# A change to a kernel

A Trainium2 kernel in Tile for eight cores. Each change is traced through the code before it is run; then its result is given, and at the end why.

## The inputs

From the reference program:

~~~python
D_MODEL = 1024
BATCH = 1
SEQ = 512
DEPTH = 1
RWKV_WIDTH = 512
HEAD_DIM = 64
N_HEADS = RWKV_WIDTH // HEAD_DIM
CONV_WIDTH = D_MODEL - RWKV_WIDTH
CONV_KERNEL = 31
CONV_PAD = CONV_KERNEL // 2
DECAY_LORA = 64
ICLR_LORA = 64
GATE_LORA = 160
N_DIR = 2
D_FF = 2816
LN_EPS = 1e-5
GN_EPS = 64e-5
NORM_EPS = 1e-12
DEEPNORM_ALPHA = (2.0 * DEPTH) ** 0.25
DEEPNORM_BETA = (8.0 * DEPTH) ** -0.25
SHIFT_COLS = 3 * RWKV_WIDTH + N_DIR * DECAY_LORA + N_DIR * ICLR_LORA + GATE_LORA
IN_COLS = SHIFT_COLS + 2 * CONV_WIDTH
RWKV_SPLITS = (RWKV_WIDTH, 2 * RWKV_WIDTH, 3 * RWKV_WIDTH,
               3 * RWKV_WIDTH + N_DIR * DECAY_LORA,
               3 * RWKV_WIDTH + N_DIR * DECAY_LORA + N_DIR * ICLR_LORA)
kernel_name = "hybrid_rwkv7_conformer_conv_deepnorm_encoder"
~~~

The reference program's inputs, by name, type and shape, before any split over the cores:

~~~text
x: bfloat16 [1, 512, 1024]
ffn1_w_in: bfloat16 [1, 1024, 5632]
ffn1_w_out: bfloat16 [1, 2816, 1024]
w_in: bfloat16 [1, 1024, 2976]
mu_prev: bfloat16 [1, 1952]
mu_next: bfloat16 [1, 1952]
w0: bfloat16 [1, 2, 512]
w2: bfloat16 [1, 2, 64, 512]
a0: bfloat16 [1, 2, 512]
a2: bfloat16 [1, 2, 64, 512]
g2: bfloat16 [1, 160, 512]
k_k: bfloat16 [1, 512]
k_a: bfloat16 [1, 512]
r_k: bfloat16 [1, 8, 64]
lnx_g: bfloat16 [1, 512]
lnx_b: bfloat16 [1, 512]
conv_dw: bfloat16 [1, 31, 512]
conv_b: bfloat16 [1, 512]
conv_ln_g: bfloat16 [1, 512]
conv_ln_b: bfloat16 [1, 512]
w_out: bfloat16 [1, 1024, 1024]
ffn2_w_in: bfloat16 [1, 1024, 5632]
ffn2_w_out: bfloat16 [1, 2816, 1024]
ln1_g: bfloat16 [1, 1024]
ln1_b: bfloat16 [1, 1024]
ln2_g: bfloat16 [1, 1024]
ln2_b: bfloat16 [1, 1024]
ln3_g: bfloat16 [1, 1024]
ln3_b: bfloat16 [1, 1024]
~~~

## The kernel

This version passes the check below. Parts that the changes do not touch are left out, as marked.

~~~python
import math
import concourse.bass as bass
from concourse import mybir, masks
F32 = mybir.dt.float32
BF = mybir.dt.bfloat16
I32 = mybir.dt.int32
ACT = mybir.ActivationFunctionType
OP = mybir.AluOpType
GROUP = [list(range(8))]
CORES = ("core_a", "core_b", "hbm")
ALPHA = 2.0 ** 0.25
S = math.exp(-0.5)
# ... lines 13 to 30 left out
class Kernel:
    def __init__(self, tc, ins, outs, pool, psum):
        self.tc, self.nc, self.ins, self.outs = tc, tc.nc, ins, outs
        self.pool, self.psum = pool, psum
        self.n = 0
    def sb(self, shape, dtype=BF, name=None, tag=None, bufs=1):
        self.n += 1
        name = (name or "t") + "_%d" % self.n
        if tag:
            return self.pool.tile(shape, dtype, name=name, tag=tag, bufs=bufs)
        return self.pool.tile(shape, dtype, name=name)
    def ps(self, shape, dtype=F32, tag="g", bufs=4):
        self.n += 1
        return self.psum.tile(shape, dtype, name="%s_%d" % (self.lab, self.n), tag=tag, bufs=bufs)
    lab = "p"
    wps = None
    def warm(self, n, cols=512):
        if self.wps is None:
            self.wps = self.psum.tile([128, 512], F32, name="warm", tag="warm", bufs=1)
        for _ in range(n):
            self.mm(self.wps[:, 0:cols], self.ident[:], self.ident[:].unsqueeze(1).broadcast_to([128, cols // 128, 128]))
    def mm(self, out, lhsT, rhs, start=True, stop=True, check=True):
        return self.nc.tensor.matmul(out, lhsT, rhs, start=start, stop=stop, skip_group_check=not check)
    def evac(self, eng, out, in_):
        if eng == "v":
            return self.nc.vector.tensor_copy(out, in_)
        return self.nc.scalar.copy(out, in_)
    def consts(self):
# ... lines 59 to 62 left out
        self.it = self.sb([128, 2, 64], I32, "iota")
        g.iota(self.it[:, 0, :], pattern=[[1, 64]], base=0, channel_multiplier=0)
        g.iota(self.it[:, 1, :], pattern=[[0, 64]], base=0, channel_multiplier=1)
        self.half = self.sb([128, 128], BF, "half")
        v.tensor_scalar(self.half[:], self.ident[:], 0.5, None, OP.mult)
        self.ones = self.sb([128, 128], BF, "ones")
        v.memset(self.ones[:], 1.0 / 1024.0)
        self.E = self.sb([128, 2, 64], BF, "E")
# ... lines 71 to 76 stand in the diff
        for t, c in ((self.bd1, 1.0), (self.bd64, 1.0 / 64.0), (self.bd512, 1.0 / 512.0)):
            v.memset(t[:], 0.0)
            v.memset(t[0:64, 0:64], c)
            v.memset(t[64:128, 64:128], c)
        self.onerow = self.sb([1, 128], BF, "onerow")
        v.memset(self.onerow[:], 1.0)
    def wkv_consts(self):
        v = self.nc.vector
        t, p = self.it[:, 0, :], self.it[:, 1, :]
        x = self.sb([128, 2, 64], I32, "xor")
        v.tensor_scalar(p, p, 63, None, OP.bitwise_and)
        v.tensor_tensor(x[:, 0, :], t, p, OP.bitwise_xor)
        v.tensor_tensor(x[:, 1, :], t, p, OP.subtract)
        tri = {}
        for nm, op in (("up_s", OP.is_gt), ("up_i", OP.is_ge), ("lo_s", OP.is_lt), ("lo_i", OP.is_le)):
            tri[nm] = self.sb([128, 64], BF, nm)
            v.tensor_scalar(tri[nm][:], x[:, 1, :], 0, None, op)
        self.tri = ((tri["up_i"], tri["up_s"], tri["lo_s"]), (tri["lo_i"], tri["lo_s"], tri["up_s"]))
        self.mpos, self.mneg = self.sb([128, 2, 64], BF, "mpos"), self.sb([128, 2, 64], BF, "mneg")
        self.mrev = self.sb([128, 64], BF, "mrev")
        for sl, a, i, b in ((slice(0, 64), "up_s", "up_i", "lo_s"), (slice(64, 128), "lo_s", "lo_i", "up_s")):
            v.tensor_copy(self.mpos[sl, 0, :], tri[a][sl])
            v.tensor_copy(self.mpos[sl, 1, :], tri[i][sl])
            v.tensor_scalar(self.mrev[sl], tri[b][sl], -1.0, None, OP.mult)
        v.tensor_scalar(self.mneg[:], self.mpos[:], -1.0, None, OP.mult)
        self.lvl = []
        for l in range(6):
            off = self.sb([128, 64], BF, "off%d" % l)
            xs = self.sb([128, 64], I32, "xsh", tag="xsh", bufs=2)
            v.tensor_scalar(xs[:], x[:, 0, :], l, None, OP.arith_shift_right)
            v.tensor_scalar(off[:], xs[:], 1, None, OP.is_equal)
            self.lvl.append(off)
        self.m2 = self.sb([128, 64], BF, "m2")
        v.tensor_tensor(self.m2[:], self.lvl[0][:], self.mrev[:], OP.mult)
# ... lines 111 to 127 left out
    def load_params(self):
        nc, ins, pid = self.nc, self.ins, self.pid
        P = self.sb([128, 128], BF, "P")
        nc.vector.memset(P[:], 0.0)
        row = [0]
        self.row = {}
# ... lines 134 to 141 left out
        for nm in ("ln1_g", "ln1_b"):
# ... lines 143 to 145 left out
        for nm, src in (("mpl", "mu_prev"), ("mnl", "mu_next")):
# ... lines 147 to 149 left out
        for nm in ("k_k", "k_a", "lnx_g", "lnx_b", "conv_b"):
# ... lines 151 to 155 left out
        for nm in ("conv_ln_g", "conv_ln_b"):
            put(nm, dup(ins[nm][0].rearrange("(m c) -> m c", c=64)), 8)
        for nm in ("ln2_g", "ln2_b", "ln3_g", "ln3_b"):
# ... lines 159 to 163 left out
    def load_params_dyn(self):
        r = self.row["mp_r"]
        for i, nm in enumerate(("mu_prev", "mu_next")):
            src = self.ins[nm][0, bass.ds(self.pid * 64, 1088)].rearrange("(j c) -> j c", c=64)[0:17:8]
# ... lines 168 to 174 left out
        self.prm = self.sb([128, 128], F32, "prm")
        nc.vector.tensor_copy(self.prm[:], pt[:, 0:128])
    def col(self, name, i=0, sl=slice(0, 128)):
        r = self.row[name] + i
        return self.prm[sl, r:r + 1]
    def derived(self):
# ... lines 181 to 194 left out
        cl = self.sb([128, 4], F32, "cl")
# ... lines 196 to 231 left out
    def load_mixer(self):
        nc, ins, pid = self.nc, self.ins, self.pid
# ... lines 234 to 246 left out
        for d in range(2):
            sl = slice(64 * d, 64 * d + 64)
            nc.gpsimd.dma_start(out=self.w2bd[sl, sl], in_=ins["w2"][0, d])
# ... lines 250 to 254 left out
    def after(self, dma, anchor):
        self.tc.add_manual_dep(dma.ins, anchor.ins.name,
                               mybir.DependencyInfo(mybir.DependencyClass.Sync, mybir.DependencyReason.DATA), reason="pace")
    def load_wout(self, anchor):
        self.wo = self.sb([128, 16, 1024], BF, "wo")
        src = self.ins["w_out"][0].rearrange("(r c) f -> c r f", c=64)
        for t in (1, 0):
            for h in range(2):
                for q in range(2):
                    r0 = t * 8 + q * 4
                    d = self.nc.sync.dma_start(out=self.wo[64 * h:64 * h + 64, r0:r0 + 4, :], in_=src[:, r0:r0 + 4, :])
                    self.after(d, anchor)
    def up_tile_bank(self):
        self.lab = "up"
        return self.ps([128, 2, 256], F32, tag="up", bufs=3)
    def up_mm(self, bank, w, j, k, xk):
        for g in range(2):
            self.mm(bank[0:HID[j], g, :], w[:, k, g, 128 * j:128 * j + HID[j]], xk,
                    start=(k == 0 and g == 0), stop=(k == 7 and g == 1), check=False)
    def swiglu(self, bank, hT, j):
        n = HID[j]
# ... lines 276 to 282 stand in the diff
            for i in range(2):
                m = 2 * m2 + i
# ... lines 285 to 291 stand in the diff
        with tc.collective(replica_groups=GROUP, shared_outs=[d for d, _, _ in pairs], sems=len(pairs)) as cc:
            incs = [cc.remote_dma_broadcast_einops(d, s, remote_sem=sem, **kw) for (d, s, kw), sem in zip(pairs, cc.sems)]
            for (d, _, _), sem, inc in zip(pairs, cc.sems, incs):
                cc.wait_inc(sem, inc, acquire=[d])
    def a2a(self, recv, send):
        self.bcast([(recv, send, dict(rearrange="R p S f -> S p R f"))])
    def sum8(self, recv):
        self.lab = "sum"
        z = self.ps([128, 256])
        for r in range(8):
            self.mm(z[:], self.half[:], recv[:, r, :], start=(r == 0), stop=(r == 7))
        return z
    def residual(self, zps, xo, n):
        v = self.nc.vector
        zz = self.sb([128, 8, 2, n], BF, "zz", tag="zz%d" % n, bufs=1 + (n == 32))
        v.scalar_tensor_tensor(zz[:, :, 0, :], xo, ALPHA, zps, OP.mult, OP.add)
        v.tensor_tensor(zz[:, :, 1, :], zz[:, :, 0, :], zz[:, :, 0, :], OP.mult)
        return zz
    def stats(self, zz, n):
        self.lab = "st"
        st = self.ps([128, 2, n])
        for m in range(8):
            self.mm(st[:], self.ones[:], zz[:, m], start=(m == 0), stop=(m == 7))
        return st
    def rstd(self, st, n, eps):
        v, s = self.nc.vector, self.nc.scalar
        var = self.sb([128, n], F32, "var", tag="var%d" % n, bufs=2)
        s.activation(var[:], st[:, 0, :], ACT.Square)
        v.tensor_tensor(var[:], st[:, 1, :], var[:], OP.subtract)
        v.tensor_scalar(var[:], var[:], 0.0, eps, OP.max, OP.add)
        s.activation(var[:], var[:], ACT.Ln)
        s.activation(var[:], var[:], ACT.Exp, scale=-0.5)
        return var
    def newton(self, var, n, parts=128, floor=1e-12):
        v = self.nc.vector
        if parts == 128:
# ... lines 328 to 347 stand in the diff
        v = self.nc.vector
        rs = self.rstd(st, n, 1e-5)
        zc = self.sb([128, 8, n], BF, "zc", tag="zc%d" % n, bufs=1 + (n == 32))
        v.tensor_tensor(zc[:], zz[:, :, 0, :], st[:, 0, :].unsqueeze(1).broadcast_to([128, 8, n]), OP.subtract)
        G, B = gains
        for f in range(0, n, 32):
            v.tensor_tensor(zc[:, :, f:f + 32], zc[:, :, f:f + 32], G[:], OP.mult)
        v.tensor_tensor(zc[:], zc[:], rs[:].unsqueeze(1).broadcast_to([128, 8, n]), OP.mult)
        for i, f in enumerate(range(0, n, 32)):
            v.tensor_tensor(out[i], zc[:, :, f:f + 32], B[:], OP.add)
    def run(self):
        tc = self.tc
        E = mybir.EngineType
        with tc.manual_schedule(engines={E.PE, E.Activation, E.DVE, E.SP}):
            self.body()
    def body(self):
        nc, ins, tc = self.nc, self.ins, self.tc
        x = ins["x"][0]
        self.xs = xs = self.sb([128, 4, 1024], BF, "x", tag="x")
        xq = lambda q: nc.sync.dma_start(out=xs[:, :, 256 * q:256 * q + 256],
# ... lines 368 to 379 stand in the diff
        w1, d1 = next(ld)
        xo_tok = self.sb([128, 8, 4, 32], BF, "xo_tok", tag="lall", bufs=2)[0:64].rearrange("p a b c -> p (a b c)")
        for h in range(2):
            nc.sync.dma_start(out=xo_tok[32 * h:32 * h + 32, :], in_=x[bass.ds(self.pid * 32 + 256 * h, 32), :])
        self.load_params_dyn()
        self.load_mixer()
# ... lines 386 to 403 stand in the diff
            b = self.up_tile_bank()
            for k in range(8):
                self.up_mm(b, w, j, k, xk(k))
            self.swiglu(b, h, j)
        x1k = lambda k: xT[1][:, k, :]
        up1(0, x1k, w1, h1)
# ... lines 410 to 424 stand in the diff
        nc.scalar.copy(x_own[:].rearrange("p m h f -> p (m h f)"), tp[:, 0:512])
        self.x1 = [self.sb([128, 8, 32], BF, "x1") for _ in range(2)]
        self.x1a = [self.sb([128, 8, 8, 32], BF, "x1a", tag="xa", bufs=2) for _ in range(2)]
        lraw = [self.sb([128, 4, 32], BF, "lraw") for _ in range(2)]
        lall = [self.sb([128, 8, 4, 32], BF, "lall", tag="lall", bufs=2) for _ in range(2)]
        rep = dict(repeat="R p f -> S p R f")
        fl3 = lambda t: t[:].rearrange("p r m f -> p r (m f)")
        fl2 = lambda t: t[:].rearrange("p m f -> p (m f)")
        def ln1_head(h):
            z = self.sum8(recv[h])
            return self.residual(z[:].rearrange("p (m f) -> p m f", m=8), x_own[:, :, h, :], 32)
        def ln1_tail(h, zz):
            st = self.stats(zz, 32)
            self.norm(zz, st, 32, self.gains[1], [self.x1[h][:]])
        def ln1_lora(h):
            lp = self.ps([128, 4, 32])
            for j, n in enumerate((128, 128, 128, 32)):
                for k in range(8):
                    self.mm(lp[0:n, j, :], self.wl[:, k, 128 * j:128 * j + n], self.x1[h][:, k, :], start=(k == 0), stop=(k == 7))
            nc.vector.tensor_copy(lraw[h][:, 0:3, :], lp[:, 0:3, :])
            nc.vector.tensor_copy(lraw[h][0:32, 3, :], lp[0:32, 3, :])
            return [(fl3(self.x1a[h]), fl2(self.x1[h]), rep), (fl3(lall[h]), fl2(lraw[h]), rep)]
        nc.gpsimd.memset(lraw[0][:, 3, :], 0.0)
        nc.gpsimd.memset(lraw[1][:, 3, :], 0.0)
# ... lines 449 to 494 stand in the diff
        w2, d2 = r
        def filler():
            self.project(1, (4,))
# ... lines 498 to 505 stand in the diff
            yield from wa
# ... lines 507 to 513 stand in the diff
                    live.remove(q)
            if next(fl, 0) == 0:
# ... lines 516 to 543 stand in the diff
        for j in range(3):
            up1(j, xk[0], w2, hh[0])
# ... lines 546 to 554 stand in the diff
        def ln3_norm(h, zz):
            st = self.stats(zz, 32)
            y = self.sb([128, 8, 32], BF, "y3")
            self.norm(zz, st, 32, self.gains[3], [y[:]])
            return y
        def ln3_out(h, y):
            tp = self.ps([128, 1024], BF)
# ... lines 562 to 567 left out
        def store(h):
            o = self.outs[0][0]
            for a in range(4):
# ... lines 571 to 584 stand in the diff
        self.warm(8)
        self.bcast([ln3_out(1, y)])
        store(1)
    th = None
    def mixer_buffers(self):
        g = self.nc.gpsimd
        self.raw = [self.sb([128, 516], BF, "raw") for _ in range(3)]
# ... lines 592 to 600 left out
    def project(self, h, js):
        self.lab = "pj"
        nc = self.nc
        if 4 in js:
            self.th = self.sb([128, 256], BF, "th")
        th = self.th
        for j in js:
            p = self.ps([128, 256])
            for k in range(8):
                self.anchor = self.mm(p[:], self.wm[:, k, j, :, :].rearrange("p a c -> p (a c)"), self.x1a[h][:, :, k, :],
                                      start=(k == 0), stop=(k == 7))
            o = 256 * h
            if j == 4:
                nc.scalar.activation(th[:], p[:], ACT.Tanh, scale=0.5)
            elif j == 3:
                nc.vector.scalar_tensor_tensor(self.u[0:64, o + 15:o + 271], th[0:64], 1.0, p[0:64], OP.add, OP.mult)
                nc.vector.scalar_tensor_tensor(self.u[64:128, o + 14:o + 270], th[64:128], 1.0, p[64:128], OP.add, OP.mult)
            else:
                nc.vector.tensor_copy(self.raw[j][0:64, o + 1:o + 257], p[0:64])
                nc.scalar.copy(self.raw[j][64:128, o + 2:o + 258], p[64:128])
# ... lines 621 to 624 left out
    def shift(self, j):
        p = self.ps([128, 512])
# ... lines 627 to 629 left out
    def lshift(self, j, n, mats):
        p = self.ps([128, 512])
# ... lines 632 to 634 left out
    def chunk_tiles(self):
        sb = self.sb
        self.GR = ((0, 192), (192, 512))
        self.SUB = ((0, 1, 2), (3, 4, 5), (6, 7))
        self.vt = [sb([128, len(ns), 64], BF, "vt") for ns in self.SUB]
        self.XS = [sb([128, 64], BF, "XS") for _ in range(8)]
# ... lines 641 to 644 left out
        self.vb = [sb([128, b - a], BF, "vb") for a, b in self.GR]
        self.vfull = sb([128, 256], BF, "vfull")
        self.gate = sb([128, 256], BF, "gate")
        self.bon = sb([128, 256], F32, "bon")
        self.ab, self.ak, self.MX, self.GT, self.H, self.R = ([None] * 8 for _ in range(6))
    def prep(self, gi):
        nc = self.nc
        v, s, g = nc.vector, nc.scalar, nc.gpsimd
        D = (slice(0, 64), slice(64, 128))
        sb = self.sb
# ... lines 655 to 661 stand in the diff
            for i, off in enumerate((1, 0, 2)):
                self.mm(p[0:n], mats[0:n, i, :], self.lora[0:n, j, off + c0:off + c1], start=(i == 0), stop=(i == 2))
            return p
        def sh(j):
            p = self.ps([128, w])
# ... lines 667 to 670 left out
        wd = T("wd")
        s.activation(wd, p[:], ACT.Tanh)
        yield
        sig = sb([64, nch, 128], BF, "sig")
        for i0 in range(0, nch, 4):
            n = min(4, nch - i0)
            lw = self.ps([64, n, 128])
            for i in range(n):
                self.mm(lw[:, i, :], wd[:, 64 * (i0 + i):64 * (i0 + i) + 64], self.w2bd[:], start=True, stop=False)
                self.mm(lw[:, i, :], self.onerow[:, 0:64], self.w0row[:], start=False, stop=True)
            s.activation(sig[:, i0:i0 + n, :], lw[:], ACT.Tanh, scale=0.5)
        v.tensor_scalar(sig[:], sig[:], 0.5, 0.5, OP.mult, OP.add)
        yield
        kp = sh(1)
        sq, kraw, kb = T("sq"), T("kraw"), T("kb")
        s.activation(sq, kp[:], ACT.Square, scale=self.nkk[:])
        v.tensor_scalar(kraw, kp[:], self.nkk[:], None, OP.mult)
        v.tensor_copy(kb, kp[:])
        yield
        ex = [self.ps([128, w]) for _ in range(3)]
# ... lines 691 to 709 left out
        ath = T("ath")
# ... lines 711 to 714 left out
        nkk, nka, a, ka, kd = (T(n) for n in ("nkk", "nka", "a", "ka", "kd"))
# ... lines 716 to 722 left out
        rb = T("rb")
        s.copy(rb, rp[:])
        vp = sh(2)
        vb = self.vb[gi]
# ... lines 727 to 729 left out
        be, kap, beh, kah = (T(n) for n in ("be", "kap", "beh", "kah"))
# ... lines 731 to 736 left out
        g.tensor_tensor(self.rkd[:, c0:c1], rb, kd, OP.mult)
        self.grp = dict(ar=ar, be=be, kap=kap, beh=beh, kah=kah, e_in=e_in, vb=vb, c0=c0)
        if gi == 0:
            g.tensor_copy(self.vfull[0:64, 0:192], vb[0:64, :])
        else:
            g.tensor_copy(self.vfull[0:64, 192:256], vb[0:64, 0:64])
            g.tensor_copy(self.vfull[64:128, :], vb[64:128, 64:320])
    def gates(self):
        self.lab = "gate"
        nc = self.nc
        v, s = nc.vector, nc.scalar
        D = (slice(0, 64), slice(64, 128))
        gd = self.sb([128, 8, 256], BF, "gd", tag="xT", bufs=2)[:].rearrange("p a b -> p (a b)")[:, 0:1024].rearrange("p (a b) -> p a b", a=2)
        for half, (j, n) in enumerate(((2, 128), (3, 32))):
            p = self.ps([128, 512])
            for i, off in enumerate((1, 0, 2)):
                self.mm(p[0:n], self.dl[j][0:n, i, :], self.lora[0:n, j, off:off + 512], start=(i == 0), stop=(i == 2))
            s.activation(gd[0:n, half, :], p[0:n], ACT.Tanh, scale=0.5)
            v.tensor_scalar(gd[0:n, half, :], gd[0:n, half, :], 1.0, None, OP.add)
        yield
        gp = self.ps([128, 256])
# ... lines 758 to 760 left out
        s.copy(self.gate[:], gp[:])
        yield
    def bonus(self):
        self.lab = "bon"
        nc = self.nc
        v = nc.vector
        D = (slice(0, 64), slice(64, 128))
        bp = self.ps([128, 256])
        for h in range(2):
# ... lines 770 to 775 stand in the diff
        s = self.nc.scalar
        D = (slice(0, 64), slice(64, 128))
        cp = self.ps([128, 256], tag="up", bufs=3)
        for j0 in range(0, 16, 4):
            for j in range(j0, j0 + 4):
                for h in range(2):
                    self.mm(cp[D[h]], self.dwd[:, j, :], self.u[:, 256 * h + 2 * j:256 * h + 2 * j + 256], start=(j == 0), stop=(j == 15))
            yield
        csend, self.crecv = self.sb([128, 256], BF, "csend"), self.sb([128, 8, 32], BF, "crecv")
        s.activation(csend[:], cp[:], ACT.Identity, bias=self.col("conv_b"))
        self.a2a(self.crecv[:], csend[:].rearrange("p (s f) -> p s f", f=32))
        yield
    def wkv(self, si, gr, e0, e1):
        nc = self.nc
        v, s, g = nc.vector, nc.scalar, nc.gpsimd
        D = (slice(0, 64), slice(64, 128))
        sb = self.sb
        ns = self.SUB[si]
        N = len(ns)
        ar = gr["ar"]
        o = ns[0] - gr["c0"] // 64
        ch = lambda t, d, i: t[D[d], 64 * (o + i):64 * (o + i) + 64]
        E0 = self.E[:, 0, :]
        bN = lambda t: t.unsqueeze(1).broadcast_to([128, N, 64])
# ... lines 800 to 806 stand in the diff
        f2 = lambda ap: ap.rearrange("p a t -> p (a t)")
        for dst, src, msk in ((ab, gr["be"], self.mneg), (ak, gr["kap"], self.mpos)):
            p = self.ps([128, N, 128])
            for i, d in pairs:
                self.mm(p[D[d], i, :], ch(src, d, i), f2(ar[D[d], o + i]))
            v.tensor_tensor(dst[:].rearrange("p n a t -> p n (a t)"), p[:],
                            f2(msk[:]).unsqueeze(1).broadcast_to([128, N, 128]), OP.mult)
            if dst is ab:
                p = self.ps([128, N, 64])
                for i, d in pairs:
                    self.mm(p[D[d], i, :], ar[D[d], o + i, 0, :], ch(gr["be"], d, i))
                M, MT = t64("M"), t64("MT")
                v.tensor_tensor(M, p[:], bN(self.m2[:]), OP.mult)
                v.tensor_tensor(M, M, bN(E0), OP.add)
                LT = ab[:, :, 0, :]
                v.tensor_tensor(MT, LT, bN(self.lvl[0][:]), OP.mult)
                v.tensor_tensor(MT, MT, bN(E0), OP.add)
                lt = [None] + [t64("lt") for _ in range(5)]
                for l in range(1, 6):
                    (v if l == 1 else g).tensor_tensor(lt[l], LT, bN(self.lvl[l][:]), OP.mult)
# ... lines 827 to 833 stand in the diff
        def side():
            for dst, src, idn in todo:
                p = self.ps([128, N, 64])
                for i, d in pairs:
                    self.mm(p[D[d], i, :], src(i, d), idn[D[d]])
                s.copy(dst, p[:])
                yield
            p = self.ps([128, N, 64])
            for i, d in pairs:
                self.mm(p[D[d], i, :], ak[D[d], i, 0, :], vt[D[d], i, :])
            s.copy(X[:, :, 1, :], p[:])
            yield
        sd = side()
        for l in range(1, 6):
            Tm = t64("T")
            p = self.ps([128, N, 64])
            for i, d in pairs:
                self.mm(p[D[d], i, :], lt[l][D[d], i, :], M[D[d], i, :])
            self.evac(e0, Tm, p[:])
            next(sd, None)
            yield
            if l < 5:
                p = self.ps([128, N, 64])
# ... lines 857 to 859 left out
                v.tensor_tensor(M2, p[:], M, OP.add)
                M = M2
            pt = self.ps([128, N, 64])
            for i, d in pairs:
                self.mm(pt[D[d], i, :], Tm[D[d], i, :], MT[D[d], i, :], start=True, stop=False)
                self.mm(pt[D[d], i, :], E0[D[d]], MT[D[d], i, :], start=False, stop=True)
# ... lines 866 to 869 left out
        for _ in sd:
# ... lines 871 to 888 left out
        for i, d in pairs:
            self.mm(p[D[d], i, :], bt[D[d], i, :], MX[D[d], i, 1, :], start=True, stop=False)
            self.mm(p[D[d], i, :], kt[D[d], i, :], vt[D[d], i, :], start=False, stop=True)
        s.copy(H, p[:])
        p = self.ps([128, N, 64])
        for i, d in pairs:
            self.mm(p[D[d], i, :], MX[D[d], i, 0, :], ab[D[d], i, 1, :])
        v.tensor_tensor(R, p[:], ar[:, o:o + N, 1, :], OP.add)
# ... lines 897 to 899 left out
        yield
    def step(self, d, n, to):
        self.lab = "stp"
        sl = (slice(0, 64), slice(64, 128))[d]
        p = self.ps([128, 64], tag=("up", "g")[d], bufs=(3, 4)[d])
        self.mm(p[sl], self.E[sl, 0, :], self.H[n][sl], start=True, stop=False)
        self.mm(p[sl], self.GT[n][sl], self.XS[n][sl], start=False, stop=True)
        self.evac("va"[d], self.XS[to][sl], p[sl])
    def rwkv_out(self, cl):
# ... lines 909 to 911 left out
        D = (slice(0, 64), slice(64, 128))
        sb = self.sb
        Y = self.ps([128, 4, 64], tag="up", bufs=3)
        for i in range(7):
# ... lines 916 to 918 left out
            if i == 0:
                for n in range(8):
                    o = Y[D[n // 4], n % 4, :]
                    vt = [self.vt[k][:, n - ns[0], :] for k, ns in enumerate(self.SUB) if n in ns][0]
                    self.mm(o, self.MX[n], self.ab[n], start=(n % 4 == 0), stop=False, check=False)
# ... lines 924 to 959 stand in the diff
        v, s = nc.vector, nc.scalar
        sb = self.sb
        crecv = self.crecv
# ... lines 963 to 980 stand in the diff
        D = (slice(0, 64), slice(64, 128))
        if t == 1:
            self.mix = [self.ps([128, 8, 32], tag="up", bufs=3) for _ in range(2)]
        for m in range(8):
            for r in range(8):
                for h in range(2):
                    first = t == 1 and m == 0 and r == 0
                    last = t == 0 and m == 7 and r == 7
                    self.mm(self.mix[h][:, m, :], self.wo[D[h], 8 * t + r, 128 * m:128 * m + 128], src[D[h], r, :],
                            start=first, stop=last, check=False)
def kernel(tc, ins, outs):
    with tc.sbuf_pool(name="sbuf", bufs=1) as pool, tc.psum_pool(name="psum", bufs=1) as psum:
        Kernel(tc, ins, outs, pool, psum).run()
~~~

## The check

Each version is built for the chip and then run in the instruction-level simulator with its race detector on. The run must end, and the outputs must be finite and agree with the reference within bounds. A version can fail by a data race, a semaphore race, a deadlock, NaN or inf, wrong values, a read of memory that it has not written, or a refusal by the build. The simulator fills memory that was never written with NaN and refuses most reads of bytes that still belong to an earlier tile. Tile gives a tile its slot at its first write; tiles of one tag take their slots in the order in which the code first writes them, while other ready work may be reordered; a deadlock over slots is found when the kernel is built. The race detector takes semaphore waits and drains, with what follows from them, as order. Queue order serves between TensorE's matmuls and transposes, except in the row-tile case below; on another engine it does not order a compute instruction's write after an earlier compute instruction's read, whatever the distance. It also counts as data races, when nothing orders them, two engines on one PSUM bank and 32-partition quadrant, reads included; two matmuls from different row tiles of one tiling mode into one bank and quadrant; and two Pool instructions in which different Q7 cores both read or both write the same 16 partitions, the cores being counted from each operand's start partition. A wait on an engine's compute instruction covers its earlier compute instructions. Most reads of SBUF or PSUM bytes last written under another tensor's name are refused, padding included.

## Change 1, to the kernel above

~~~diff
--- before.py
+++ after.py
@@ -71,6 +71,8 @@
         v.tensor_tensor(
             self.E[:], self.ident[:, 0:64].unsqueeze(1).broadcast_to([128, 2, 64]),
             self.ident[:, 64:128].unsqueeze(1).broadcast_to([128, 2, 64]), OP.add)
+        self.cen = self.sb([128, 64], BF, "cen")
+        v.tensor_scalar(self.cen[:], self.E[:, 0, :], -1.0 / 64.0, None, OP.add)
         self.nE = self.sb([128, 64], BF, "nE")
         v.tensor_scalar(self.nE[:], self.E[:, 0, :], -1.0, None, OP.mult)
         self.bd1, self.bd64, self.bd512 = (self.sb([128, 128], BF, n) for n in ("bd1", "bd64", "bd512"))
@@ -276,7 +278,7 @@
         sg = self.sb([128, 256], BF, "sg", tag="sg", bufs=2)
         self.nc.scalar.activation(sg[0:n], bank[0:n, 0, :], ACT.Silu)
         self.nc.vector.tensor_tensor(hT[0:n, j, :], bank[0:n, 1, :], sg[0:n], OP.mult)
-    def down(self, hT, d, send, ms):
+    def down(self, hT, d, send, ms, engs="va"):
         self.lab = "dn"
         for m2 in ms:
             bank = self.ps([128, 2, 256])
@@ -285,7 +287,7 @@
                 for j in range(3):
                     self.mm(bank[:, i, :], d[0:HID[j], j, 128 * m:128 * m + 128], hT[0:HID[j], j, :],
                             start=(j == 0), stop=(j == 2))
-            self.evac("va"[m2 % 2], send[:, :, 2 * m2:2 * m2 + 2, :].rearrange("p s m f -> p m s f"),
+            self.evac(engs[m2 % 2], send[:, :, 2 * m2:2 * m2 + 2, :].rearrange("p s m f -> p m s f"),
                       bank[:].rearrange("p m (s f) -> p m s f", s=8))
     def bcast(self, pairs):
         tc = self.tc
@@ -328,20 +330,23 @@
             v.tensor_scalar(var[:], var[:], floor, None, OP.max)
         y = self.sb([parts, n], F32, "rs")
         t = self.sb([parts, n], F32, "rt")
-        v.tensor_scalar(y[:].bitcast(I32), var[:].bitcast(I32), 1, None, OP.arith_shift_right)
-        v.tensor_scalar(y[:].bitcast(I32), y[:].bitcast(I32), -1, 0x5F3759DF, OP.mult, OP.add)
-        for _ in range(3):
+        v.tensor_scalar(y[:].bitcast(I32), var[:].bitcast(I32), -0.5, 0x5F3759DF, OP.mult, OP.add)
+        for _ in range(2):
             v.tensor_tensor(t[:], y[:], y[:], OP.mult)
             v.scalar_tensor_tensor(t[:], var[:], -0.5, t[:], OP.mult, OP.mult)
             v.scalar_tensor_tensor(y[:], t[:], 1.5, y[:], OP.add, OP.mult)
         return y
-    def gain_tiles(self, ln):
+    def gain_tiles(self, ln, half=False):
         g = self.nc.gpsimd
         out = []
         for nm in ("_g", "_b"):
             t = self.sb([128, 8, 32], BF, ln + nm)
             r = self.row[ln + nm]
-            g.tensor_copy(t[:], self.prm[:, r:r + 8].unsqueeze(2).broadcast_to([128, 8, 32]))
+            src = self.prm[:, r:r + 8].unsqueeze(2).broadcast_to([128, 8, 32])
+            if half:
+                g.tensor_scalar(t[:], src, 0.5, None, OP.mult)
+            else:
+                g.tensor_copy(t[:], src)
             out.append(t)
         return out
     def norm(self, zz, st, n, gains, out):
@@ -368,12 +373,14 @@
                                          in_=x[:, 256 * q:256 * q + 256].rearrange("(t p) f -> p t f", p=128))
         nc.scalar.preload_act_table(ACT.Silu)
         xq(0)
+        xq(1)
         self.pid = nc.sync.partition_id()
         self.consts()
         self.load_params()
         ld = self.load_ffn(1, 4)
         next(ld)
-        for q in range(1, 4):
+        next(ld)
+        for q in range(2, 4):
             next(ld)
             xq(q)
         next(ld)
@@ -386,18 +393,22 @@
         self.warm(12, 256)
         xT = [self.sb([128, 8, 256], BF, "xT", tag="xT", bufs=2) for _ in range(2)]
         banks = [self.up_tile_bank() for _ in range(3)]
-        for q in range(4):
+        def xt(q):
             for k in (2 * q, 2 * q + 1):
                 tp = self.ps([128, 1024], BF)
                 for t in range(4):
                     nc.tensor.transpose(tp[:, 128 * t:128 * t + 128], xs[:, t, 128 * k:128 * k + 128], self.ident[:])
                 nc.vector.tensor_copy(xT[0][:, k, :], tp[:, 0:256])
                 nc.scalar.copy(xT[1][:, k, :], tp[:, 256:512])
+        xt(0)
+        for q in range(4):
             for k in (2 * q, 2 * q + 1):
                 for j in range(3):
                     self.up_mm(banks[j], w1, j, k, xT[0][:, k, :])
+                if q < 3 and k == 2 * q:
+                    xt(q + 1)
         x_own = self.sb([128, 8, 2, 32], BF, "x_own")
-        h0, h1 = (self.sb([128, 3, 256], BF, "hT") for _ in range(2))
+        h0, h1 = (self.sb([128, 3, 256], BF, "hT", tag="hT", bufs=2) for _ in range(2))
         for j in range(3):
             self.swiglu(banks[j], h0, j)
         def up1(j, xk, w, h):
@@ -410,15 +421,17 @@
         send = [self.sb([128, 8, 8, 32], BF, "send", tag="send", bufs=2) for _ in range(2)]
         recv = [self.sb([128, 8, 256], BF, "recv", tag="recv", bufs=2) for _ in range(2)]
         flat = lambda t: t[:].rearrange("p s m f -> p s (m f)")
-        self.wkv_consts()
         self.down(h0, d1, send[0], range(4))
         self.a2a(recv[0][:], flat(send[0]))
         self.params_transpose()
         up1(1, x1k, w1, h1)
-        self.derived()
+        self.wkv_consts()
         up1(2, x1k, w1, h1)
         nc.scalar.preload_act_table_set("natural_log_exp_and_others")
         self.gains = {i: self.gain_tiles("ln%d" % i) for i in (1, 2, 3)}
+        self.gains["c"] = self.gain_tiles("conv_ln", True)
+        self.gneps = self.sb([128, 1], F32, "gneps")
+        nc.gpsimd.memset(self.gneps[:], 64e-5)
         tp = self.ps([128, 1024], BF)
         for m in range(8):
             nc.tensor.transpose(tp[:, 64 * m:64 * m + 64], xo_tok[:, 128 * m:128 * m + 128], self.ident[0:64, 0:64])
@@ -449,46 +462,46 @@
         self.mixer_buffers()
         self.chunk_tiles()
         zz = ln1_head(0)
-        self.down(h1, d1, send[1], range(2))
+        self.down(h1, d1, send[1], range(2), "aa")
         ln1_tail(0, zz)
-        self.down(h1, d1, send[1], range(2, 4))
-        self.warm(4)
+        self.down(h1, d1, send[1], range(2, 4), "aa")
+        self.warm(2)
         self.bcast([(recv[1][:], flat(send[1]), dict(rearrange="R p S f -> S p R f"))] + ln1_lora(0))
+        self.derived()
+        self.warm(6)
+        zz = ln1_head(1)
+        self.project(0, (1,))
+        ln1_tail(1, zz)
         self.conv_taps()
-        self.warm(8)
-        self.project(0, (1, 0))
-        zz = ln1_head(1)
-        self.project(0, (2,))
-        ln1_tail(1, zz)
+        self.project(0, (0, 2))
+        self.bcast(ln1_lora(1))
         nc.scalar.preload_act_table_set("exp_and_others")
-        self.project(0, (4, 3))
         self.lora_in(0, lall[0])
         pa = self.prep(0)
         next(pa)
-        self.bcast(ln1_lora(1))
-        for _ in pa:
-            pass
-        wa = self.wkv(0, self.grp, "v", "a")
-        for _ in range(5):
-            next(wa)
-            self.warm(1)
+        self.project(0, (4,))
+        next(pa)
+        self.project(0, (3,))
+        next(pa)
+        next(pa)
+        pb = self.prep(1)
         self.lora_in(1, lall[1])
-        pb = self.prep(1)
-        def proj_b():
-            next(pb)
-            self.project(1, (1,))
-            yield
-            next(pb)
-            self.project(1, (0,))
-            yield
-            next(pb)
-            self.project(1, (2,))
-            self.load_wout(self.anchor)
-            yield
-            for _ in pb:
-                yield
-        for _ in proj_b():
-            next(wa, None)
+        self.project(1, (1,))
+        next(pa)
+        next(pb)
+        self.project(1, (0,))
+        next(pa, None)
+        next(pb)
+        self.project(1, (2,))
+        self.load_wout(self.anchor)
+        ga = self.grp
+        next(pb)
+        wa = self.wkv(0, ga, "v", "a")
+        next(pb)
+        next(wa)
+        next(pb)
+        next(wa)
+        next(pb, None)
         ld = self.load_ffn(2, 2)
         for r in ld:
             pass
@@ -498,8 +511,8 @@
             yield
             self.project(1, (3,))
             yield
+            yield from self.conv()
             yield from self.gates()
-            yield from self.conv()
             yield from self.bonus()
         fl = filler()
         def first():
@@ -507,7 +520,7 @@
             for i in range(3):
                 self.step(0, i, i + 1)
                 yield
-        live = [first(), self.wkv(1, self.grp, "v", "a"), self.wkv(2, self.grp, "a", "a")]
+        live = [first(), self.wkv(1, self.grp, "a", "a"), self.wkv(2, self.grp, "a", "a")]
         while live:
             for q in list(live):
                 if next(q, 0) == 0:
@@ -516,28 +529,24 @@
                 self.warm(1)
         for _ in fl:
             pass
-        cl = self.conv_ln()
-        self.rwkv_out(cl)
-        yc = self.yc
-        self.out_proj(1, yc)
-        self.warm(8)
+        self.rwkv_out(self.conv_ln())
         self.out_proj(0, self.yrecv)
         x2 = [self.sb([128, 8, 32], BF, "x2") for _ in range(2)]
         x2a = [self.sb([128, 8, 8, 32], BF, "x2a", tag="xa", bufs=2) for _ in range(2)]
-        zz = self.sb([128, 8, 2, 64], BF, "zz2", tag="zz64")
+        zz = [self.residual(self.mix[h][:], self.x1[h][:], 32) for h in range(2)]
+        self.warm(3)
+        st = []
         for h in range(2):
-            f = slice(32 * h, 32 * h + 32)
-            nc.vector.scalar_tensor_tensor(zz[:, :, 0, f], self.x1[h][:], ALPHA, self.mix[h][:], OP.mult, OP.add)
-        nc.vector.tensor_tensor(zz[:, :, 1, :], zz[:, :, 0, :], zz[:, :, 0, :], OP.mult)
-        self.warm(4)
-        st = self.stats(zz, 64)
-        self.norm(zz, st, 64, self.gains[2], [x2[0][:], x2[1][:]])
+            st.append(self.stats(zz[h], 32))
+            self.warm(1)
+        for h in range(2):
+            self.norm(zz[h], st[h], 32, self.gains[2], [x2[h][:]])
         nc.scalar.preload_act_table(ACT.Silu)
         self.bcast([(fl3(x2a[h]), fl2(x2[h]), rep) for h in range(2)])
-        self.warm(22)
+        self.warm(15)
         send = [self.sb([128, 8, 8, 32], BF, "send", tag="send", bufs=2) for _ in range(2)]
         recv = [self.sb([128, 8, 256], BF, "recv", tag="recv", bufs=2) for _ in range(2)]
-        hh = [self.sb([128, 3, 256], BF, "hT") for _ in range(2)]
+        hh = [self.sb([128, 3, 256], BF, "hT", tag="hT", bufs=2) for _ in range(2)]
         xk = [lambda k, h=h: x2a[h][:, :, k, :] for h in range(2)]
         fin = [self.sb([128, 256], BF, "fin") for _ in range(2)]
         fina = [self.sb([128, 8, 256], BF, "fina", tag="xT", bufs=2) for _ in range(2)]
@@ -546,9 +555,6 @@
         up1(0, xk[1], w2, hh[1])
         self.down(hh[0], d2, send[0], range(4))
         self.a2a(recv[0][:], flat(send[0]))
-        up1(1, xk[1], w2, hh[1])
-        up1(2, xk[1], w2, hh[1])
-        nc.scalar.preload_act_table_set("natural_log_exp_and_others")
         def ln3_head(h):
             z = self.sum8(recv[h])
             return self.residual(z[:].rearrange("p (m f) -> p m f", m=8), x2[h][:], 32)
@@ -571,14 +577,16 @@
                 eng = (nc.sync, nc.scalar)[a % 2]
                 eng.dma_start(out=o[256 * h:256 * h + 256, 256 * a:256 * a + 256].rearrange("(r f) c -> f r c", f=32),
                               in_=fina[h][32 * a:32 * a + 32, :, :])
+        up1(1, xk[1], w2, hh[1])
         zz = ln3_head(0)
-        self.down(hh[1], d2, send[1], range(2))
+        up1(2, xk[1], w2, hh[1])
+        nc.scalar.preload_act_table_set("natural_log_exp_and_others")
         y = ln3_norm(0, zz)
-        self.down(hh[1], d2, send[1], range(2, 4))
+        self.down(hh[1], d2, send[1], range(4), "aa")
         pair = ln3_out(0, y)
         self.bcast([(recv[1][:], flat(send[1]), dict(rearrange="R p S f -> S p R f")), pair])
         store(0)
-        self.warm(12)
+        self.warm(7)
         zz = ln3_head(1)
         self.warm(3)
         y = ln3_norm(1, zz)
@@ -655,7 +663,8 @@
         c0, c1 = self.GR[gi]
         w = c1 - c0
         nch = w // 64
-        T = lambda name, dt=BF: sb([128, 320], dt, name, tag="p_" + name)[:, 0:w]
+        alias = dict(rb="wd", ath="sq", be="kraw", beh="kb", kap="a", kah="ka")
+        T = lambda name: sb([128, w], BF, name, tag="p%d_%s" % (gi, alias.get(name, name)))[:]
         TT = lambda o, a_, b_: v.tensor_tensor(o, a_, b_, OP.mult)
         def lsh(j, n, mats):
             p = self.ps([128, w])
@@ -770,6 +779,8 @@
             self.mm(bp[D[h]], self.rkb[:], self.rkd[:, 256 * h:256 * h + 256])
         v.tensor_tensor(self.bon[:], bp[:], self.vfull[:], OP.mult)
         v.tensor_scalar(self.bon[:], self.bon[:], self.col("lnx_b"), None, OP.add)
+        v.tensor_tensor(self.bon[:], self.bon[:], self.gate[:], OP.mult)
+        v.tensor_scalar(self.gate[:], self.gate[:], self.col("lnx_g"), None, OP.mult)
         yield
     def conv(self):
         self.lab = "cv"
@@ -800,7 +811,7 @@
         bufs = dict(M=2, MT=2, T=2, lt=5)
         def t64(name):
             if name in bufs:
-                return sb([128, 3, 64], BF, name, tag="%s_%d" % (name, si % 2), bufs=bufs[name])[:, 0:N]
+                return sb([128, N, 64], BF, name, tag="%s_%d" % (name, si), bufs=bufs[name])[:]
             return sb([128, N, 64], BF, name)[:]
         pairs = [(i, d) for i in range(N) for d in range(2)]
         ab, ak = sb([128, N, 2, 64], BF, "ab"), sb([128, N, 2, 64], BF, "ak")
@@ -827,7 +838,7 @@
         yield
         X = sb([128, N, 2, 64], BF, "X")
         bt, kt, vt = t64("bt"), t64("kt"), self.vt[si]
-        todo = [(vt[:], lambda i, d: ch(gr["vb"], d, i), E0),
+        todo = [(vt[:], lambda i, d: ch(gr["vb"], d, i), self.cen[:]),
                 (X[:, :, 0, :], lambda i, d: ar[D[d], o + i, 0, :], E0),
                 (bt, lambda i, d: ch(gr["beh"], d, i), self.nE[:]),
                 (kt, lambda i, d: ch(gr["kah"], d, i), E0)]
@@ -924,36 +935,30 @@
                     self.mm(o, vt, self.ak[n], start=False, stop=False, check=False)
             else:
                 self.warm(1, 256)
+            next(cl, None)
+            next(cl, None)
+            next(cl, None)
+        for _ in cl:
+            pass
         nc.scalar.preload_act_table_set("natural_log_exp_and_others")
         for n in (3, 4, 2, 5, 1, 6, 0, 7):
             self.mm(Y[D[n // 4], n % 4, :], self.XS[n][:], self.R[n], start=False, stop=(n in (0, 7)), check=False)
-        yy = sb([128, 2, 256], BF, "yy")
+        y2, yg = sb([128, 256], BF, "y2"), sb([128, 256], F32, "yg")
         yf = Y[:].rearrange("p n t -> p (n t)")
-        v.tensor_copy(yy[:, 0, :], yf)
-        v.tensor_tensor(yy[:, 1, :], yy[:, 0, :], yy[:, 0, :], OP.mult)
+        s.activation(y2[:], yf, ACT.Square)
+        v.tensor_tensor(yg[:], yf, self.gate[:], OP.mult)
+        self.warm(1)
+        st = self.ps([128, 256])
+        self.mm(st[:], self.bd64[:], y2[:])
+        var = sb([128, 256], F32, "gv")
+        s.activation(var[:], st[:], ACT.Ln, bias=self.gneps[:])
+        s.activation(var[:], var[:], ACT.Exp, scale=-0.5)
+        v.tensor_tensor(yg[:], yg[:], var[:], OP.mult)
+        ysend, self.yrecv = sb([128, 256], BF, "ysend"), sb([128, 8, 32], BF, "yrecv")
+        v.tensor_tensor(ysend[:], yg[:], self.bon[:], OP.add)
+        self.a2a(self.yrecv[:], ysend[:].rearrange("p (s f) -> p s f", f=32))
+        self.out_proj(1, self.yc)
         self.warm(2)
-        st = self.ps([128, 2, 256])
-        self.mm(st[:].rearrange("p a b -> p (a b)"), self.bd64[:], yy[:].rearrange("p a b -> p (a b)"))
-        msq, var = sb([128, 256], F32, "gm"), sb([128, 256], F32, "gv")
-        s.activation(msq[:], st[:, 0, :], ACT.Square)
-        yn = sb([128, 256], F32, "yn")
-        v.tensor_tensor(yn[:], yy[:, 0, :], st[:, 0, :], OP.subtract)
-        v.tensor_tensor(var[:], st[:, 1, :], msq[:], OP.subtract)
-        v.tensor_scalar(var[:], var[:], 0.0, 64e-5, OP.max, OP.add)
-        s.activation(var[:], var[:], ACT.Ln)
-        s.activation(var[:], var[:], ACT.Exp, scale=-0.5)
-        v.tensor_scalar(yn[:], yn[:], self.col("lnx_g"), None, OP.mult)
-        v.tensor_tensor(yn[:], yn[:], var[:], OP.mult)
-        v.tensor_tensor(yn[:], yn[:], self.bon[:], OP.add)
-        ysend, self.yrecv = sb([128, 256], BF, "ysend"), sb([128, 8, 32], BF, "yrecv")
-        v.tensor_tensor(ysend[:], yn[:], self.gate[:], OP.mult)
-        self.a2a(self.yrecv[:], ysend[:].rearrange("p (s f) -> p s f", f=32))
-        for _ in cl:
-            self.warm(2)
-        self.yc = sb([128, 8, 32], BF, "yc")
-        nc.scalar.preload_act_table(ACT.Silu)
-        s.activation(self.yc[:], self.czc[:], ACT.Silu)
-        nc.scalar.preload_act_table_set("natural_log_exp_and_others")
     def conv_ln(self):
         self.lab = "cln"
         nc = self.nc
@@ -963,18 +968,42 @@
         cz = sb([128, 8, 2, 32], BF, "cz")
         v.tensor_copy(cz[:, :, 0, :], crecv[:])
         v.tensor_tensor(cz[:, :, 1, :], crecv[:], crecv[:], OP.mult)
-        st = self.ps([128, 2, 32])
+        yield
+        st = self.ps([128, 2, 32], tag="up", bufs=3)
         for r in range(8):
             self.mm(st[:], self.bd512[:], cz[:, r], start=(r == 0), stop=(r == 7))
         yield
-        rs = self.rstd(st, 32, 1e-5)
-        zc = sb([128, 8, 32], F32, "czc")
-        v.tensor_tensor(zc[:], crecv[:], st[:, 0, :].unsqueeze(1).broadcast_to([128, 8, 32]), OP.subtract)
-        v.tensor_tensor(zc[:], zc[:], rs[:].unsqueeze(1).broadcast_to([128, 8, 32]), OP.mult)
-        g8 = lambda nm: self.prm[:, self.row[nm]:self.row[nm] + 8].unsqueeze(2).broadcast_to([128, 8, 32])
-        v.tensor_tensor(zc[:], zc[:], g8("conv_ln_g"), OP.mult)
-        v.tensor_tensor(zc[:], zc[:], g8("conv_ln_b"), OP.add)
-        self.czc = zc
+        mean, var = sb([128, 32], F32, "cmean"), sb([128, 32], F32, "cvar")
+        v.tensor_copy(mean[:], st[:, 0, :])
+        v.tensor_tensor(var[:], mean[:], mean[:], OP.mult)
+        yield
+        v.tensor_tensor(var[:], st[:, 1, :], var[:], OP.subtract)
+        v.tensor_scalar(var[:], var[:], 0.0, 1e-5, OP.max, OP.add)
+        yield
+        y, t = sb([128, 32], F32, "crs"), sb([128, 32], F32, "crt")
+        v.tensor_scalar(y[:].bitcast(I32), var[:].bitcast(I32), -0.5, 0x5F3759DF, OP.mult, OP.add)
+        zc = sb([128, 8, 32], BF, "czc")
+        b = lambda t: t[:].unsqueeze(1).broadcast_to([128, 8, 32])
+        v.tensor_tensor(zc[:], crecv[:], b(mean), OP.subtract)
+        yield
+        for _ in range(2):
+            v.tensor_tensor(t[:], y[:], y[:], OP.mult)
+            yield
+            v.scalar_tensor_tensor(t[:], var[:], -0.5, t[:], OP.mult, OP.mult)
+            yield
+            v.scalar_tensor_tensor(y[:], t[:], 1.5, y[:], OP.add, OP.mult)
+            yield
+        G, B = self.gains["c"]
+        v.tensor_tensor(zc[:], zc[:], b(y), OP.mult)
+        yield
+        v.tensor_tensor(zc[:], zc[:], G[:], OP.mult)
+        v.tensor_tensor(zc[:], zc[:], B[:], OP.add)
+        yield
+        th = sb([128, 8, 32], BF, "cth")
+        s.activation(th[:], zc[:], ACT.Tanh)
+        yield
+        self.yc = sb([128, 8, 32], BF, "yc")
+        v.scalar_tensor_tensor(self.yc[:], th[:], 1.0, zc[:], OP.add, OP.mult)
         yield
     def out_proj(self, t, src):
         self.lab = "op"
~~~

### Trace

1. Diff in order.
 - `consts`: adds `cen` [128,64] BF.
 - `down`: `engs` argument.
 - `newton`: -0.5 seed, two rounds.
 - `gain_tiles`: `half`.
 - Loads: `xq(1)` earlier; `xt` pipelined.
 - `hT` becomes a tag with 2 slots.
 - `wkv_consts` and `derived` moved; `gains["c"]` and `gneps` added.
 - Middle schedule: `pa`, `pb`, `wa` interleaved anew.
 - `conv` before `gates`.
 - LN2 split in halves (tags zz32, zc32, var32).
 - LN3 reordered.
 - `prep`: tags `p0_*`/`p1_*` with aliases.
 - `bonus` folds the gate; `t64` tags per `si`; `vt` through `cen`.
 - `rwkv_out` and `conv_ln` rewritten, the latter with `st` in tag "up".

2. Loads. Before: one `next(ld)`, three in the loop, one, then `w1, d1 = next(ld)`: six. After: two, two, one, one: six again. `xt(0)` fills k=0,1; after k=2q of each q below 3, `xt(q+1)` fills 2q+2 and 2q+3; the last call is q=2, giving k=6,7. Every `xT[0][:, k, :]` is written before its `up_mm`. `tp` is 1024 bf16, one 2 KiB bank of "g"; the up banks keep their own bits, since `first_mm` clears only its own bank.

3. Is the Newton seed legal with -0.5 on int32? The Trainium skill's VectorE page says the engine computes in fp32, integer operands being converted, and immediates are fp32. So bits × -0.5 + 0x5F3759DF is formed in fp32 and returned to int32, with rounding of some tens of units, which is harmless. Error after two rounds is about 5e-6. Finite and tight enough.

4. Centred v. `cen` = E0 - 1/64; both 63/64 and -1/64 are exact in bf16. The matmul gives vt[t,c'] = v[c',t] - mean over 64 channels. `vt` enters `X[:, :, 1, :]`, `H` and `Y`, all linear in v, with value channels last in the state and on partitions in Y. So Y has zero mean per head, and `bd64` on y2 is the variance. `bonus` still uses the uncentred `vfull`. Algebra: old (yn·g·rs + bon)·gate; new yf·(gate·g)·rs + bon·gate. Equal. `gate` is written in `gates`, which precedes `bonus` in the filler, and `bon` takes the gate before the gate is scaled.

5. Conv branch. Half gains give zc = z/2; (tanh(z/2)+1)·z/2 is z·sigmoid(z). `conv_ln_g` and `conv_ln_b` have 8 rows each, as `put(..., 8)` shows. The generator has about 15 yields; seven trips of three `next` give 21, and the loop after it drains anything left. `self.yc` is therefore set before `self.out_proj(1, self.yc)`. `crecv` is bound at the first `next`, after the filler ran `conv`. Tanh comes before the preload of the log/exp set, Ln and Exp after it.

6. "up" slots, three. In the loop Y holds one, `st` of `conv_ln` one, a `step(0, …)` tile one. Can these block? `st` is released after `v.tensor_tensor(var[:], st[:, 1, :], …)`, two yields after its matmuls; each step tile is evacuated at once. Three suffice. The two `mix` tiles need two, with Y's readers already queued ahead. No cycle.

7. Y is read by ScalarE (`y2`) and VectorE (`yg`), adjacent, same bank. Two readers would collide on the chip, but both access one tile, and Tile serializes same-bank pairs of two engines within a tensor. Closed. `yg` takes one PSUM input, as allowed. `gneps` is memset by Pool long before its use as the Ln bias.

8. Middle schedule. `pa` gets five plain `next` and one defaulted; `pb` likewise. Three yields of `prep` are printed; the others are in left-out lines, and nothing is guessed from them. With five yields, `ga = self.grp` is taken after `pa` ends, before `pb` overwrites it, and `wkv(1, self.grp…)` comes after `pb` ends. Inputs: stage 3 reads raw[1], written by `project(0,(1,))` for `pa` and `project(1,(1,))` for `pb`; raw[0] and raw[2] are projected before the later stages of each. `lora_in(1)` precedes `next(pb)`.

9. "g" banks: `ex` takes three of four. May `pa` and `pb` both hold `ex`? `pb` reaches its fourth stage only after `pa` has been run to its end. Between `pa`'s stages the interleaved work (`project`, `lsh`) uses one bank at a time and evacuates it before its yield. It fits.

10. Aliases, one slot each. rb over wd: wd is last read by the `lw` matmuls in stage 2, rb is written much later. ath over sq, be over kraw, beh over kb, kap over a, kah over ka: the readers stand in left-out lines. The order printed, `be, kap, beh, kah` allocated after `nkk … kd`, is compatible; a late read of ka after kah's write could be a slot deadlock, but no printed line shows one. `T` lost its dtype argument; every printed call gives only a name. The prefixes p0/p1 are what keeps `prep(1)` from waiting on wkv(0)'s reads of be and kap.

11. `hT`: first writes h0, h1, hh[0], hh[1]; h0 and h1 are last read in `down` before LN1's second collective. Only rows `0:HID[j]` are written and read, so no foreign padding is read. M, MT, T, lt now have tags per si, so three concurrent wkv streams do not share slots; this adds about 2.8 KB, while hT gives back 3 KB and the zz64/zc64 tiles vanish. A full space total cannot be formed.

12. Moved setup. `wkv_consts` needs `it`, from `consts`; its results are first read in `prep`. `derived` now runs after LN1's first collective; the printed code between uses `self.gains`, built from `self.prm`, and `self.wl`. `conv_taps` still comes after it. The bodies of `derived` and `mixer_buffers` are left out.

13. LN2 and LN3. Two `residual` calls use zz32 with two slots; two `st` in "g"; `norm` with n=32 makes one trip, writing out[0]=x2[h]. In LN3 `up1(2, …)` finishes its Silu before the log/exp preload, and `ln3_norm` follows that. `down(..., range(4), "aa")` fills all of send[1] before the collective.

14. Weighing. No printed line gives a fault. The riskiest new access is the aliased one-slot tags in `prep`; for rb over wd it is closed by the `lw` matmuls ending before `s.copy(rb, rp[:])`, the rest leaning on unseen lines. Apart from the Newton steps, the value changes are algebraically exact. The version is expected to pass, with a slot deadlock the likeliest way to be wrong.

Verdict before the run: it passes the check (chance of passing: 77 in 100).

### Result

The version passed the check.

## Why change 1 passed

A near version deadlocked:

~~~text
concourse.bass_interp.DeadlockException: Deadlock detected!
Tile beh_250_1218 (needed by I-1224, InstTensorTensor from kernel.py::667) is waiting for a slot of tag 'p_beh' of pool 'sbuf' (bufs=1); all of that tag's slots are held by beh_195_1008.
Tile pj_272_1304 (needed by I-1305, InstMatmult from kernel.py::53) is waiting for a slot of tag 'g' of pool 'psum' (bufs=4); all of that tag's slots are held by pj_254_1237, pj_260_1263, pj_261_1271, pj_269_1294.
If the tiles on a line above must be live at the same time, raise bufs= for their tag or give some of them another tag.
[cut]
~~~

From that version to this one:

~~~diff
--- before.py
+++ after.py
@@ -409,5 +409,5 @@
                     xt(q + 1)
         x_own = self.sb([128, 8, 2, 32], BF, "x_own")
-        h0, h1 = (self.sb([128, 3, 256], BF, "hT") for _ in range(2))
+        h0, h1 = (self.sb([128, 3, 256], BF, "hT", tag="hT", bufs=2) for _ in range(2))
         for j in range(3):
             self.swiglu(banks[j], h0, j)
@@ -547,5 +547,5 @@
         send = [self.sb([128, 8, 8, 32], BF, "send", tag="send", bufs=2) for _ in range(2)]
         recv = [self.sb([128, 8, 256], BF, "recv", tag="recv", bufs=2) for _ in range(2)]
-        hh = [self.sb([128, 3, 256], BF, "hT") for _ in range(2)]
+        hh = [self.sb([128, 3, 256], BF, "hT", tag="hT", bufs=2) for _ in range(2)]
         xk = [lambda k, h=h: x2a[h][:, :, k, :] for h in range(2)]
         fin = [self.sb([128, 256], BF, "fin") for _ in range(2)]
@@ -664,5 +664,6 @@
         w = c1 - c0
         nch = w // 64
-        T = lambda name, dt=BF: sb([128, 320], dt, name, tag="p_" + name)[:, 0:w]
+        alias = dict(rb="wd", ath="sq", be="kraw", beh="kb", kap="a", kah="ka")
+        T = lambda name: sb([128, w], BF, name, tag="p%d_%s" % (gi, alias.get(name, name)))[:]
         TT = lambda o, a_, b_: v.tensor_tensor(o, a_, b_, OP.mult)
         def lsh(j, n, mats):
@@ -811,5 +812,5 @@
         def t64(name):
             if name in bufs:
-                return sb([128, 3, 64], BF, name, tag="%s_%d" % (name, si % 2), bufs=bufs[name])[:, 0:N]
+                return sb([128, N, 64], BF, name, tag="%s_%d" % (name, si), bufs=bufs[name])[:]
             return sb([128, N, 64], BF, name)[:]
         pairs = [(i, d) for i in range(N) for d in range(2)]
~~~

The easiest place to break was `prep(1)` running ahead of the first `wkv`. The new order takes only two `next(wa)` before `next(pb, None)`, while `bt` is the third entry of `todo`, and `side()` advances one entry per level. So the matmul reading `gr["beh"]` of `prep(0)` is written after the last stage of `prep(1)`.

The near version kept `tag="p_" + name` with one slot. Its message says so: beh_250_1218, needed by I-1224, waits for 'p_beh', held by beh_195_1008. pj_272_1304 waits for a 'g' bank, all four held. Likely the banks' evacuations sit behind the stalled `TT` on VectorE, whose order is manual, so the read that would release beh_195 cannot run.

In this version `tag="p%d_%s" % (gi, alias.get(name, name))` gives the two calls separate slots, so that wait cannot arise. Each alias joins two names within one call; the readers of several old names are left out, and the build found no cycle.

The earlier kernel shared 'p_beh' safely: `for _ in range(5)` over `next(wa)`, then one more per stage, put `wkv` further ahead, likely past `bt`. The deciding rule, that a new tile of a one-slot tag waits while an older tile holds the slot, comes from the message; that the slot is taken at the first write comes from the check's text.

On a chip. No chip run of this version is shown, and a pass in the simulator leaves that open.

The trace in hindsight. The decisive remark is in step 10: the prefixes "p0/p1 are what keeps `prep(1)` from waiting on wkv(0)'s reads". It names `be` and `kap`; the near run stopped at `beh`, whose reader comes later in `wkv`. Step 14 then ranked the aliased one-slot tags within `prep` as riskiest, and called only `rb` over `wd` closed; the near fault lay between the two calls, not in an alias.

The recounts hold: six loads, 15 yields against 21, 2816 bytes added by the `t64` tags, 3072 given back by `hT`.

Steps 8, 9, 10 and 12 leaned on left-out lines: the stages of `prep`, the readers of `ka`, and the body of `derived`. The pass settles their build and simulator doubts, a late read of `ka` among them, and also the space total that step 11 could not form.

To carry over. When a change lets one generator call run ahead of another, check each one-slot tag both calls write: a reader of the first call's tile that a manual engine order, a slot or data can hold behind the second call's first write must be written before that write, or the tags must differ per call, or `bufs=` be raised.
